# A change to a kernel

A Trainium2 kernel in raw Bass. Each change is traced through the code before it is run; then its result is given, and at the end why.

## The inputs

From the reference program:

~~~python
D_MODEL = 1024
BATCH = 1
SEQ = 1024
DEPTH = 1
DEC_BATCH = 8
DEC_SEQ = 1
PAST_LEN = 256
PAGE_SIZE = 128
N_HEADS = 8
HEAD_DIM = 64
ATT_WIDTH = N_HEADS * HEAD_DIM
IDX_HEADS = 4
IDX_DIM = 64
TOPK_MAX = 256
Q_BLOCK = 128
N_BUCKETS = 32
MAX_DISTANCE = 128
SSM_WIDTH = 512
GROUP = 16
N_GROUPS = SSM_WIDTH // GROUP
STATE_DIM = 64
DT_MIN = 0.001
DT_MAX = 0.1
D_FF = 4 * D_MODEL
CONV_W = 3
EPS = 1e-6
SPLITS = (ATT_WIDTH, ATT_WIDTH, ATT_WIDTH, IDX_HEADS * IDX_DIM, IDX_DIM, IDX_HEADS, SSM_WIDTH, D_MODEL, D_MODEL)
IN_WIDTH = sum(SPLITS)
kernel_name = "dsa_s5_gated_hybrid_step"
~~~

The reference program's inputs, by name, type and shape:

~~~text
x_prompt: float32 [1, 1024, 1024]
x_sample: float32 [8, 1, 1024]
cache_k: float32 [1, 20, 128, 8, 64]
cache_v: float32 [1, 20, 128, 8, 64]
cache_kidx: float32 [1, 20, 128, 64]
state_ssm_re: float32 [1, 8, 32, 64]
state_ssm_im: float32 [1, 8, 32, 64]
state_conv: float32 [1, 8, 2, 8192]
page_table: int32 [8, 2]
rel_bias: float32 [32, 8]
w_in: float32 [1, 1024, 4420]
g_pre_mix: float32 [1, 1024]
g_post_mix: float32 [1, 1024]
lam_re: float32 [1, 32, 64]
lam_im: float32 [1, 32, 64]
log_dt: float32 [1, 32]
b_re: float32 [1, 32, 64, 16]
b_im: float32 [1, 32, 64, 16]
c_re: float32 [1, 32, 16, 64]
c_im: float32 [1, 32, 16, 64]
d_skip: float32 [1, 512]
w_glu: float32 [1, 512, 512]
b_glu: float32 [1, 512]
w_att_out: float32 [1, 512, 1024]
w_ssm_out: float32 [1, 512, 1024]
w_o: float32 [1, 1024, 1024]
g_pre_ffn: float32 [1, 1024]
g_post_ffn: float32 [1, 1024]
w_up: float32 [1, 1024, 8192]
conv_w: float32 [1, 3, 8192]
conv_b: float32 [1, 8192]
w_down: float32 [1, 4096, 1024]
~~~

## The kernel

This version passes the check below. Parts that the changes do not touch are left out, as marked.

~~~python
# ... lines 1 to 4 stand in the diff
from concourse import mybir
ALU = mybir.AluOpType
ACT = mybir.ActivationFunctionType
AX = mybir.AxisListType
F32 = mybir.dt.float32
F32R = mybir.dt.float32r
I32 = mybir.dt.int32
P = 128
D = 1024
KD = D // P
NP = 1024
NS = 8
T = NP + NS
NT = NP // P
TILES = [(i * P, P) for i in range(NT)] + [(NP, NS)]
CH = T // 3
BANK = 512
H, HD = 8, 64
AW = H * HD
# ... lines 24 to 26 left out
SK = PAST + 1
STOPK = SK // 4
NB = 32
SW, GC, NG, ST = 512, 16, 32, 64
L = 8
NC = NP // L
# ... lines 33 to 35 left out
LATE_ROUNDS = 12
TAKEN = -3.4e38
HIDE = -1.0e30
Q0, K0, V0, QI0, KI0, U0, GA0, GS0 = 0, 512, 1024, 1536, 1792, 1860, 2372, 3396
def split3(pe, out, wh, wl, xh, xl, first, last):
    pe.matmul(out, wh, xh, start=first, stop=False)
# ... lines 42 to 50 stand in the diff
def thirds(ps, slot, m=P):
    return ps[0:m, 3 * slot:3 * slot + 3, 0:CH]
def as_thirds(ap):
    return ap.rearrange("p (c t) -> p c t", c=3)
def newton_rstd(dve, rstd, std, var, done, base=0):
    dve.reciprocal(rstd[:, :], std[:, :]).then_inc(done, 1)
# ... lines 57 to 65 left out
def phase_norm(nc, g):
    with ExitStack() as ctx:
        sb = lambda n, s, d=F32: ctx.enter_context(nc.sbuf_tensor(n, s, d))
# ... lines 69 to 77 left out
        sem = g.sem
# ... lines 79 to 83 left out
        xn_done, turned, hi_done, lo_done = (sem("n_" + s) for s in ("xn_done", "turned", "hi_done", "lo_done"))
        block = ctx.enter_context(nc.Block())
        @block.sync
        def _(sp):
            xv = g.x_prompt.rearrange("b (i p) d -> p (b i) d", p=P)
            sp.dma_start(gain[:, :], g.g_pre_mix.partition_broadcast(P)).then_inc(gain_in, 16)
            sp.dma_start(g.ident[:, :], g.c_ident).then_inc(ident_in, 16)
            for q, (a, b) in enumerate(groups):
# ... lines 92 to 95 left out
        def _(act):
# ... lines 97 to 113 left out
            for i, (t0, n) in enumerate(TILES):
# ... lines 115 to 119 left out
                act.wait_ge(turned, i + 1)
                act.activation(g.hT_h[:, :, t0:t0 + n],
                               psf[:, (i % 2) * 1024:(i % 2) * 1024 + 1024].rearrange(
                                   "p (k t) -> p k t", k=KD)[:, :, 0:n], ACT.Copy).then_inc(hi_done, 1)
        @block.vector
        def _(dve):
# ... lines 126 to 133 left out
            def low_part(i):
                t0, n = TILES[i]
                dve.wait_ge(hi_done, i + 1)
                dve.tensor_tensor(g.hT_l[:, :, t0:t0 + n],
                                  psf[:, (i % 2) * 1024:(i % 2) * 1024 + 1024].rearrange(
                                      "p (k t) -> p k t", k=KD)[:, :, 0:n],
                                  g.hT_h[:, :, t0:t0 + n].bitcast(F32), ALU.subtract).then_inc(lo_done, 1)
            for i, (_, n) in enumerate(TILES):
                for q, (a, _) in enumerate(groups):
                    if i == a:
                        norms(q)
                if i >= 2:
                    dve.wait_ge(turned, i - 1)
# ... lines 147 to 152 left out
        def _(pe):
            pe.wait_ge(ident_in, 16)
            for i, (_, n) in enumerate(TILES):
# ... lines 156 to 158 left out
                for k in range(KD):
                    o = (i % 2) * 1024 + k * P
                    mm = pe.transpose(psf[:, o:o + n], xn[0:n, i % 2, k * P:(k + 1) * P], g.ident[0:n, 0:n])
                mm.then_inc(turned, 1)
def phase_project(nc, g):
    with ExitStack() as ctx:
        sb = lambda n, s, d=F32: ctx.enter_context(nc.sbuf_tensor(n, s, d))
        ps, sem = g.ps, g.sem
        wst = sb("j_wst", [P, 2, KD, P])
        wh = sb("j_wh", [P, 2, KD, P], F32R)
        wl = sb("j_wl", [P, 2, KD, P], F32R)
# ... lines 170 to 192 left out
        s_done, rel_done, acc_done, dve_step = (sem("j_" + s) for s in ("s_done", "rel_done", "acc_done", "dve_step"))
# ... lines 194 to 202 left out
        def scores_of(u):
            return [s for s in range(4 * (u - SU), 4 * (u - SU) + 4) if 0 <= s < len(scores)]
# ... lines 205 to 207 left out
        def _(sp):
# ... lines 209 to 232 left out
            def tok_store(n):
# ... lines 234 to 236 left out
                if kind == "u":
                    dst = g.d_u.rearrange("(k l) c -> k l c", l=L)[:, :, m * P:(m + 1) * P]
                else:
                    dst = outs[kind][0].rearrange("(i p) c -> p i c", p=P)[:, :, m * P:(m + 1) * P]
                sp.dma_start(dst, tok[:, n % 2, :, :]).then_inc(tok_out[n % 2], 16)
                if m == 3:
                    q = n // 4
                    sp.wait_ge(sam_copied, q + 1)
                    dst = g.d_us if kind == "u" else outs[kind][1]
                    sp.dma_start(dst, tok_s[:, q, :]).then_inc(sam_out, 16)
# ... lines 247 to 267 left out
        def _(pool):
# ... lines 269 to 277 left out
            for n in range(len(tail)):
# ... lines 279 to 286 left out
                pool.tensor_copy(kvs[:, n // 4, n % 4, :], ring[:, u % 2, NP:T]).then_inc(kvs_done, 1)
        @block.scalar
        def _(act):
            def high(u, s, n, half):
                act.wait_ge(w_in[s], half)
                if not isinstance(u, int) or u >= 2:
                    act.wait_ge(unit_done, u - 1)
                act.activation(wh[:, s, :, 0:n], wst[:, s, :, 0:n], ACT.Copy).then_inc(w_hi, 1)
            def relu(s):
                i, _ = scores[s]
                n = (i + 1) * P
                act.wait_ge(s_done, s + 1)
# ... lines 299 to 307 left out
            for u in range(NLEAD):
                col, n, kind = units[u]
                for s in scores_of(u)[0:2]:
# ... lines 311 to 313 left out
                for s in scores_of(u)[2:]:
# ... lines 315 to 321 left out
                dst = {"qi": lambda: g.qiT[:, u, :], "kw": lambda: g.kwT[:, :], "q": lambda: g.qT[:, u - 3, :]}[kind]()
                if kind == "kw":
                    act.activation(as_thirds(g.kiT2[ID:P, :]), thirds(ps, u % 2, ID), ACT.Copy)
                act.activation(as_thirds(dst), thirds(ps, u % 2, n), ACT.Copy).then_inc(evac, 1)
# ... lines 326 to 365 left out
        def _(dve):
# ... lines 367 to 372 left out
            def top_rounds(n, last):
                while n > 0 and at[0] <= last:
# ... lines 375 to 390 left out
            for s, (i, h) in enumerate(scores):
# ... lines 392 to 404 left out
                top_rounds(2, i if h == JH - 1 else i - 1)
            top_rounds(10 ** 6, NT - 1)
        @block.tensor
        def _(pe):
            def unit(u, s, n):
# ... lines 410 to 422 stand in the diff
                if s >= 1:
                    pe.wait_ge(rel_done, s)
                else:
                    pe.wait_ge(kw_copied, 2)
                r = (h % 2) * ID
                keys = g.kwT if h % 2 == 0 else g.kiT2
                for c in range(0, (i + 1) * P, BANK):
                    n = min(BANK, (i + 1) * P - c)
                    mm = pe.matmul(psf[:, 6 * BANK + c:6 * BANK + c + n], g.qiT[r:r + ID, h // 2, i * P:(i + 1) * P],
                                   keys[r:r + ID, c:c + n], start=True, stop=True)
                mm.then_inc(s_done, 1)
            g.par.turn_lambda(pe, g)
            for u in range(NLEAD):
# ... lines 436 to 438 left out
                if u == 3:
                    pe.wait_ge(g.par.c_copied, 2)
                    pe.wait_ge(evac, 3)
                    for i, (t0, n) in enumerate(TILES):
                        o = (6 if i < 7 else 7) * BANK + (i if i < 7 else i - 7) * 68
                        mm = pe.transpose(psf[0:n, o:o + 68], g.kwT[:, t0:t0 + n], g.ident[0:68, 0:68])
# ... lines 445 to 448 left out
            def turn(n):
                u = TAIL0 + n
                kind = tail[n][2]
                pe.wait_ge(evac, u + 1)
                if n >= 1:
                    pe.wait_ge(tok_copied, n)
                    if n % 4 == 0:
                        pe.wait_ge(sam_copied, n // 4)
                else:
                    pe.wait_ge(rel_done, len(scores))
                for i in range(NT):
                    src = ring[:, u % 2, i:NP:L] if kind == "u" else ring[:, u % 2, i * P:(i + 1) * P]
                    o = 6 * BANK + i * P
                    mm = pe.transpose(psf[:, o:o + P], src, g.ident[:, :])
                mm.then_inc(tok_turned, 1)
                if n % 4 == 3:
                    pe.wait_ge(tok_copied, n + 1)
                    pe.wait_ge(kvs_done, kvs_count(n))
                    for m in range(4):
                        mm = pe.transpose(ps[0:NS, 6, m * P:(m + 1) * P], kvs[:, n // 4, m, :], g.ident[:, :])
                    mm.then_inc(sam_turned, 1)
            for n in range(len(tail)):
                u = TAIL0 + n
                unit(u, u % 2, P)
                if n:
                    turn(n - 1)
            turn(len(tail) - 1)
def over(ap, n):
    return ap.unsqueeze(len(ap.shape)).broadcast_to([*ap.shape, n])
# ... lines 478 to 480 left out
class SsmParameters:
    def __init__(self, nc, stack, sem):
        sb = lambda n, s, d=F32: stack.enter_context(nc.sbuf_tensor("r_" + n, s, d, side="right"))
# ... lines 484 to 507 left out
    def load_small(self, sp, g):
        for q, src in enumerate((g.lam_re, g.lam_im)):
            for half in range(2):
                sp.dma_start(self.lam_st[:, q, half, :], src).then_inc(self.par_in, 16)
# ... lines 512 to 516 left out
    def load_large(self, sp, g):
        for dst, lo_, hi_ in ((self.b_x, g.b_re, g.b_im), (self.b_s, g.b_im, g.b_re)):
            sp.dma_start(dst[0:ST, :, :], lo_.rearrange("g p c -> p g c")).then_inc(self.bc_in, 16)
            sp.dma_start(dst[ST:P, :, :], hi_.rearrange("g p c -> p g c")).then_inc(self.bc_in, 16)
        for q, (lo_, hi_) in enumerate(((g.c_re, g.c_im), (g.c_im, g.c_re))):
            for half, src in enumerate((lo_, hi_)):
                sp.dma_start(self.c_st[:, q, :, half * ST:(half + 1) * ST],
                             src.rearrange("(a g) c p -> (g c) a p", a=4)).then_inc(self.bc_in, 16)
    def sines(self, act):
        act.wait_ge(self.dve_par, 1)
        act.activation(self.value(8), self.value(6), ACT.Sin).then_inc(self.act_par, 1)
        act.activation(self.value(9), self.value(6), ACT.Sin, scale=0.5).then_inc(self.act_par, 1)
    def turn_lambda(self, pe, g):
        ps = g.ps
        pe.wait_ge(self.par_in, 16 * 8)
        for q in range(2):
            mm = pe.transpose(ps[:, 6, q * NG:(q + 1) * NG], self.lam_st[:, q, :, :].rearrange("g a p -> g (a p)"),
                              g.ident[0:NG, 0:NG])
        mm.then_inc(self.lam_turned, 1)
    def turn_c(self, pe, g):
        ps = g.ps
        pe.wait_ge(self.bc_in, 16 * 8)
        pe.wait_ge(self.lam_copied, 1)
        for q in range(2):
            for a in range(4):
                mm = pe.transpose(ps[:, 7 - q, a * P:(a + 1) * P], self.c_st[:, q, a, :], g.ident[:, :])
        mm.then_inc(self.c_turned, 1)
    def discretise(self, dve, g):
        ps, steps = g.ps, [0]
# ... lines 546 to 619 left out
        for dst, bank in ((self.c_x, 7), (self.c_s, 6)):
# ... lines 621 to 650 left out
def phase_ssm(nc, g):
    GB, NBATCH = 8, NG // 8
    US0 = 32
    with ExitStack() as ctx:
        sb = lambda n, s, d=F32: ctx.enter_context(nc.sbuf_tensor("s_" + n, s, d))
        ps, sem0 = g.ps, g.sem
        sem = lambda n: sem0("s_" + n)
# ... lines 658 to 668 left out
        kt, us_grp = low[0:GC, :, :, :], low[US0:US0 + NS, :, :, :]
# ... lines 670 to 688 left out
        y_done, y_gelu, y_turned, y_copied, last_turned, last_copied, last_out = (
            sem(n) for n in ("y_done", "y_gelu", "y_turned", "y_copied", "last_turned", "last_copied", "last_out"))
# ... lines 691 to 694 left out
        def _(sp):
# ... lines 696 to 703 left out
            for q, parts in enumerate(((g.state_re, g.state_im), (g.state_im, g.state_re))):
                for half, src in enumerate(parts):
                    rows = src.rearrange("s g p -> (s g) p").rearrange("(t r) p -> r t p", r=P)
                    sp.dma_start(st[:, :, q, half * ST:(half + 1) * ST], rows).then_inc(st_in, 16)
            sp.wait_ge(zeroed, 1)
            for b in range(NBATCH):
# ... lines 710 to 712 left out
                if b >= 2:
                    sp.wait_ge(y_done, b - 1)
                for l in range(L):
                    sp.dma_start(mi[l * GC:(l + 1) * GC, b % 2, :, l * GC:P],
                                 kt[:, :, 0:L - l, :].rearrange("c g l d -> c g (l d)")).then_inc(mi_in[b % 2], 16)
# ... lines 718 to 725 left out
        def _(pool):
# ... lines 727 to 746 left out
            def output_weights(b):
                gs, s = slice(b * GB, (b + 1) * GB), b % 2
                if b >= 2:
                    pool.wait_ge(y_done, b - 1)
# ... lines 751 to 754 left out
            def skip_weights(b):
# ... lines 756 to 759 left out
                pool.tensor_tensor(kt[:, :, 0, :], kt[:, :, 0, :], skip[:, :, :], ALU.add).then_inc(kt_ready, 1)
# ... lines 761 to 775 left out
        def _(act):
# ... lines 777 to 782 left out
            def u_copy(b):
                act.wait_ge(u_turned, b + 1)
                if b >= 2:
                    act.wait_ge(y_done, b - 1)
# ... lines 787 to 797 left out
            for b in range(NBATCH):
# ... lines 799 to 814 left out
                act.wait_ge(y_done, b + 1)
# ... lines 816 to 824 left out
                act.activation(g.gT[:, b, NP:T], ps[:, 7, 0:NS], ACT.Copy).then_inc(y_copied, 1)
# ... lines 826 to 829 left out
        def _(dve):
# ... lines 831 to 860 left out
            for b in range(NBATCH):
# ... lines 862 to 874 left out
                if b:
                    dve.wait_ge(y_done, b)
# ... lines 877 to 893 left out
        def _(pe):
# ... lines 895 to 921 left out
            for b in range(NBATCH):
# ... lines 923 to 963 left out
                mm.then_inc(y_done, 1)
                pe.wait_ge(y_gelu, b + 1)
                for l in range(L):
                    pe.transpose(psf[:, l * P:(l + 1) * P], y[:, l, :], g.ident[:, :])
                pe.transpose(ps[:, 7, 0:NS], ys[:, :], g.ident[0:NS, 0:NS]).then_inc(y_turned, 1)
            pe.wait_ge(x1_ready, 1)
            pe.transpose(ps[0:NG, 4, 0:P], x_last[:, :], g.ident[:, :])
            for t in range(2):
                mm = pe.transpose(ps[:, 5, t * P:(t + 1) * P],
                                  x1[:, 4 * t:4 * t + 4, :].rearrange("p s g -> p (s g)"), g.ident[:, :])
# ... lines 974 to 980 left out
def phase_glu(nc, g):
    with ExitStack() as ctx:
        sb = lambda n, s, d=F32: ctx.enter_context(nc.sbuf_tensor("l_" + n, s, d))
        ps, sem = g.ps, lambda n: g.sem("l_" + n)
        wst = sb("wst", [P, 4, SW])
        wh, wl = sb("wh", [P, 4, SW], F32R), sb("wl", [P, 4, SW], F32R)
        xh, xl = sb("xh", [P, 4, T], F32R), sb("xl", [P, 4, T], F32R)
# ... lines 988 to 1009 left out
        def _(act):
# ... lines 1011 to 1019 left out
            act.activation(xh[:, 0:2, :], g.gT[:, 0:2, :], ACT.Copy).then_inc(x_hi, 1)
            act.wait_ge(w_in, 16)
            act.activation(wh[:, :, :], wst[:, :, :], ACT.Copy).then_inc(w_hi, 1)
            act.activation(xh[:, 2:4, :], g.gT[:, 2:4, :], ACT.Copy).then_inc(x_hi, 1)
            for h in range(H):
# ... lines 1025 to 1027 left out
                act.activation(drow[:, h % 2, :], ps[:, 6 + h % 2, 0:DIST], ACT.Copy, scale=8.0).then_inc(d_copied, 1)
# ... lines 1029 to 1031 left out
        def _(dve):
            dve.wait_ge(c_in, 32)
            dve.tensor_copy(rel_rep[:, :, :], over(rel_t[:, :], P)).then_inc(rel_ready, 1)
            dve.wait_ge(x_hi, 1)
            dve.tensor_tensor(xl[:, 0:2, :], g.gT[:, 0:2, :], xh[:, 0:2, :].bitcast(F32), ALU.subtract).then_inc(x_lo, 1)
            dve.wait_ge(w_hi, 1)
            dve.tensor_tensor(wl[:, :, :], wst[:, :, :], wh[:, :, :].bitcast(F32), ALU.subtract).then_inc(w_lo, 1)
            dve.wait_ge(x_hi, 2)
            dve.tensor_tensor(xl[:, 2:4, :], g.gT[:, 2:4, :], xh[:, 2:4, :].bitcast(F32), ALU.subtract).then_inc(x_lo, 1)
# ... lines 1041 to 1046 left out
        def _(pe):
            pe.wait_ge(c_in, 32)
            pe.wait_ge(rel_ready, 1)
            for m in range(4):
# ... lines 1051 to 1057 left out
                if m:
                    project(pe, ps, m % 2, wh[:, :, cs], wl[:, :, cs], xh, xl, 4).then_inc(done, 1)
                    continue
                pe.wait_ge(w_lo, 1)
                for a in (0, 2):
                    pe.wait_ge(x_lo, a // 2 + 1)
                    mm = project(pe, ps, 0, wh[:, a:a + 2, cs], wl[:, a:a + 2, cs], xh[:, a:a + 2, :], xl[:, a:a + 2, :], 2,
                                 first=a == 0, last=a == 2)
                mm.then_inc(done, 1)
def phase_attention(nc, g):
    with ExitStack() as ctx:
# ... lines 1069 to 1075 stand in the diff
        nci = sb("nci", [P, P])
        mask01 = sb("mask01", [P, P + 2 * P])
        b31 = sb("b31", [P, H])
# ... lines 1079 to 1100 stand in the diff
        def bank(t):
            return TB + t % TRING
        @block.sync
        def _(sp):
            table = g.d_bias[:, P - 1:P - 1 + P * (DIST - 1)].rearrange("h (p m) -> p h m", m=DIST - 1)
# ... lines 1106 to 1109 left out
            sp.dma_start(vv[:, :, :], g.v_prompt.rearrange("(i p) c -> p i c", p=P)).then_inc(v_in, 16)
# ... lines 1111 to 1119 left out
        def _(pool):
            def mask_bias(n, e):
                i, m = divmod(n, 4)
                w, near = (i + 1) * P, min(2 * P, (i + 1) * P)
                if n:
                    pool.wait_ge(l_done, 2 * n + e - 1)
                if m == 0 and w > near:
                    if i == NT - 1:
                        pool.wait_ge(late, 2 * LATE_ROUNDS + 1)
# ... lines 1129 to 1139 stand in the diff
            mask_bias(0, 1)
            for n in range(NPAIR):
# ... lines 1142 to 1149 stand in the diff
                k, w = 2 * n + e, (n // 4 + 1) * P
# ... lines 1151 to 1179 stand in the diff
            dve.memset(mask01[:, P:2 * P], 0.0)
            dve.tensor_scalar(mask01[:, 0:P], nci[:, :], HIDE, None, ALU.mult)
            dve.tensor_scalar(mask01[:, 2 * P:3 * P], nci[:, :], HIDE, None, ALU.mult).then_inc(m_ready, 1)
            dve.tensor_scalar(b31[:, :], b31[:, :], 8.0, None, ALU.mult).then_inc(m_ready, 1)
            dve.wait_ge(m_ready, 2)
            dve.wait_ge(t_in, 16 * 2)
            dve.tensor_tensor(t8[:, :, :], t8[:, :, :], over(b31[:, :], 2 * P), ALU.subtract).then_inc(t_ready, 1)
            def logits(n, e):
# ... lines 1188 to 1195 stand in the diff
                dve.wait_ge(l_done, k + 1)
                dve.tensor_scalar(nmx[:, k:k + 1], mx[:, k:k + 1], -1.0, None, ALU.mult).then_inc(nmx_done, 1)
            def recip(n, e):
# ... lines 1199 to 1216 stand in the diff
                dve.max(m8[:, :], sc).then_inc(late, 1)
                dve.wait_ge(late, 2 * k + 1)
                dve.match_replace(out=sc, in_to_replace=m8[:, :], in_values=sc, imm_value=TAKEN).then_inc(late, 1)
                dve.wait_ge(late, 2 * k + 2)
# ... lines 1221 to 1240 stand in the diff
        def _(pe):
            def scores(n):
                i, m = divmod(n, 4)
                w = (i + 1) * P
                if n:
                    pe.wait_ge(l_done, 2 * n)
                for c in range(0, w, BANK):
                    nc_ = min(BANK, w - c)
                    for e in range(2):
                        r = e * HD
                        mm = pe.matmul(psf[:, e * 1024 + c:e * 1024 + c + nc_], g.qT[r:r + HD, m, i * P:(i + 1) * P],
                                       g.kT[r:r + HD, m, c:c + nc_], start=True, stop=True)
                        if c + nc_ == w:
                            mm.then_inc(s_done, 1)
            def turn(n):
                for f in range(1 + (n // 4 >= 4)):
# ... lines 1257 to 1292 stand in the diff
        sb = lambda n, s, d=F32: ctx.enter_context(nc.sbuf_tensor("a_" + n, s, d))
        ps, sem = g.ps, lambda n: g.sem("a_" + n)
        psf = ps[:, :, :].rearrange("p b c -> p (b c)")
        kk, vv = sb("k", [P, 2, 2, AW]), sb("v", [P, NS, 2, AW])
        vs = sb("vs", [NS, AW])
# ... lines 1298 to 1311 left out
        lg, dmsk = sb("lg", [BH, SK]), sb("dmsk", [BH, SK])
        mx, nmx, den, rden = (sb(n, [BH, 1]) for n in ("mx", "nmx", "den", "rden"))
# ... lines 1314 to 1325 left out
        k_turned, k_copied, lg_done, msk_done, msk_ready, bias_done, bias_ready, exp_done, p_ready, p_turned, p_copied, y_done, y_own, y_summed = (
            sem(n) for n in ("k_turned", "k_copied", "lg_done", "msk_done", "msk_ready", "bias_done", "bias_ready",
                             "exp_done", "p_ready", "p_turned", "p_copied", "y_done", "y_own", "y_summed"))
        dv, nmx_done, kc = sem("dve_step"), sem("nmx_done"), sem("kcol")
        block = ctx.enter_context(nc.Block())
        @block.sync
        def _(sp):
            for n, (dst, src) in enumerate(((own[:, :], g.c_own), (ownT32[:, :], g.c_own32), (ownT64[:, :], g.c_own64),
                                            (jsel[ID:ID + JH, :], g.c_jsel), (rel_t[:, :], g.rel_bias),
                                            (onehot[:, :], g.c_onehot_s), (hsel[:, :], g.c_headsel))):
                sp.dma_start(dst, src).then_inc(c_in, 16)
# ... lines 1337 to 1345 left out
        def _(pool):
# ... lines 1347 to 1350 left out
            for b in range(NS):
                for q in range(2):
                    pool.dma_start(vv[:, b, q, :], g.cache_v[bass.ds(pages[2 * b + q], 1), :, :].rearrange(
                        "a p c -> p (a c)")).then_inc(v_in[b], 16)
        @block.scalar
        def _(act):
            for b in range(NS):
# ... lines 1358 to 1361 left out
                act.activation(kxT[:, b % 2, PAST:SK], g.kwT[0:ID, NP + b:NP + b + 1], ACT.Copy).then_inc(kx_copied, 1)
            for b in range(NS):
# ... lines 1364 to 1368 left out
                act.activation(kTb[:, b % 2, :, PAST:SK], g.kT[:, :, NP + b:NP + b + 1], ACT.Copy).then_inc(k_copied, 1)
            act.wait_ge(nmx_done, 1)
            act.activation(lg[:, :], lg[:, :], ACT.Exp, bias=nmx[:, 0:1], accum_out=den[:, 0:1]).then_inc(exp_done, 1)
# ... lines 1372 to 1379 left out
        def _(dve):
# ... lines 1381 to 1387 left out
            for j in range(JH):
                r = (j % 2) * ID
                dve.tensor_copy(qmf[:, j:j + (NS * JH + JH) * (NS - 1) + 1:NS * JH + JH], g.qiT[r:r + ID, j // 2, NP:T])
            for h in range(H):
                r = (h % 2) * HD
                q = qb[r:r + HD, h // 2, :, :].rearrange("p b n -> p (b n)")
                ins = dve.tensor_copy(q[:, h:h + (BH + H) * (NS - 1) + 1:BH + H], g.qT[r:r + HD, h // 2, NP:T])
# ... lines 1395 to 1415 left out
            dve.tensor_scalar(nmx[:, :], mx[:, :], -1.0, None, ALU.mult).then_inc(nmx_done, 1)
# ... lines 1417 to 1419 left out
            dve.tensor_scalar(pself[:, :], ownT64[:, :], lg[:, PAST:SK], None, ALU.mult).then_inc(p_ready, 1)
            dve.wait_ge(y_done, 1)
            dve.tensor_tensor(yb[:, :].rearrange("p (h c) -> p h c", h=H), ps[0:BH, 1, :].rearrange("p (h c) -> p h c", h=H),
                              over(hsel[:, :], HD), ALU.mult).then_inc(y_own, 1)
# ... lines 1424 to 1428 left out
        def _(pe):
            pe.wait_ge(setup, 1)
            pe.wait_ge(c_in, 16 * 7)
            pe.matmul(ps[0:NS * JH, 7, 0:NS], jsel[ID:ID + JH, :], g.kwT[ID:ID + JH, NP:T], start=True, stop=True).then_inc(w_done, 1)
# ... lines 1433 to 1475 left out
            pe.transpose(ps[0:NS, 0, 2 * BH:3 * BH], pself[:, :], g.ident[0:BH, 0:BH]).then_inc(p_turned, 1)
# ... lines 1477 to 1483 left out
            mm.then_inc(y_done, 1)
# ... lines 1485 to 1490 left out
def phase_merge(nc, g):
    with ExitStack() as ctx:
        sb = lambda n, s, d=F32: ctx.enter_context(nc.sbuf_tensor("m_" + n, s, d))
        ps, sem = g.ps, lambda n: g.sem("m_" + n)
        wst = sb("wst", [P, 2, 8, P])
        wh, wl = sb("wh", [P, 2, 8, P], F32R), sb("wl", [P, 2, 8, P], F32R)
# ... lines 1497 to 1518 left out
        def _(pool):
            for m in range(8):
                s = m % 2
                pool.wait_ge(w_hi, m + 1)
                pool.tensor_tensor(wl[:, s, :, :], wst[:, s, :, :], wh[:, s, :, :].bitcast(F32), ALU.subtract).then_inc(w_lo, 1)
        @block.scalar
        def _(act):
            for m in range(9):
                if m < 8:
# ... lines 1528 to 1530 left out
                    act.activation(wh[:, m % 2, :, :], wst[:, m % 2, :, :], ACT.Copy).then_inc(w_hi, 1)
# ... lines 1532 to 1550 left out
        def _(pe):
            for m in range(8):
                s = m % 2
                pe.wait_ge(w_lo, m + 1)
                for q, (xh, xl) in enumerate(((g.ya_h, g.ya_l), (g.ys_h, g.ys_l))):
                    if m:
                        pe.wait_ge(prod, 2 * m - 1 + q)
                    project(pe, ps, q, wh[:, s, 4 * q:4 * q + 4, :], wl[:, s, 4 * q:4 * q + 4, :], xh, xl, 4).then_inc(done, 1)
def phase_out(nc, g):
    with ExitStack() as ctx:
        sb = lambda n, s, d=F32: ctx.enter_context(nc.sbuf_tensor("o_" + n, s, d))
        ps, sem = g.ps, lambda n: g.sem("o_" + n)
        psf = ps[:, :, :].rearrange("p b c -> p (b c)")
        wst = sb("wst", [P, 2, D])
        wh, wl = sb("wh", [P, KD, D], F32R), sb("wl", [P, KD, D], F32R)
# ... lines 1566 to 1573 left out
        w_hi, w_lo, g_in, done, z_done, ss_done, var_done, std_done, r_done, x2_done, xn_done, turned, hi_done, lo_done = (
            sem(n) for n in ("w_hi", "w_lo", "g_in", "done", "z_done", "ss_done", "var_done", "std_done", "r_done",
# ... lines 1576 to 1588 left out
        def _(sp):
# ... lines 1590 to 1607 left out
            for i, (t0, n) in enumerate(TILES):
                if i >= 2:
                    store(i - 2)
                src = g.x_prompt.rearrange("b t d -> (b t) d")[t0:t0 + n, :] if i < NT else \
                    g.x_sample.rearrange("b t d -> (b t) d")
                sp.dma_start(x[0:n, i % 2, :], src).then_inc(x_in[i % 2], 16)
# ... lines 1614 to 1619 left out
        def _(pool):
            for k in range(KD):
                pool.wait_ge(w_hi, k + 1)
                pool.tensor_tensor(wl[:, k, :], wst[:, k % 2, :], wh[:, k, :].bitcast(F32), ALU.subtract).then_inc(w_lo, 1)
        @block.scalar
        def _(act):
            for k in range(KD):
                act.wait_ge(w_in[k % 2], 16 * (k // 2 + 1))
                act.activation(wh[:, k, :], wst[:, k % 2, :], ACT.Copy).then_inc(w_hi, 1)
# ... lines 1629 to 1636 left out
            def high(i):
                t0, n = TILES[i]
                act.wait_ge(turned, i + 1)
                act.activation(g.xT_h[:, :, t0:t0 + n], psf[:, 4 * BANK:6 * BANK].rearrange(
                    "p (k t) -> p k t", k=KD)[:, :, 0:n], ACT.Copy).then_inc(hi_done, 1)
# ... lines 1642 to 1664 left out
        def _(dve):
# ... lines 1666 to 1674 left out
            def low(i):
                t0, n = TILES[i]
                dve.wait_ge(hi_done, i + 1)
                dve.tensor_tensor(g.xT_l[:, :, t0:t0 + n], psf[:, 4 * BANK:6 * BANK].rearrange(
                    "p (k t) -> p k t", k=KD)[:, :, 0:n], g.xT_h[:, :, t0:t0 + n].bitcast(F32), ALU.subtract).then_inc(lo_done, 1)
# ... lines 1680 to 1690 left out
            for i in range(9):
# ... lines 1692 to 1701 left out
                if i:
                    dve.wait_ge(turned, i)
# ... lines 1704 to 1711 left out
        def _(pe):
            def turn(i):
                n = rows(i)
                pe.wait_ge(xn_done, i + 1)
                if i:
                    pe.wait_ge(lo_done, i)
                for k in range(KD):
                    o = 4 * BANK + k * P
                    mm = pe.transpose(psf[:, o:o + n], xn[0:n, k * P:(k + 1) * P], g.ident[0:n, 0:n])
                mm.then_inc(turned, 1)
# ... lines 1722 to 1749 left out
def phase_ffn(nc, g):
    with ExitStack() as ctx:
        sb = lambda n, s, d=F32: ctx.enter_context(nc.sbuf_tensor("f_" + n, s, d))
        ps, sem = g.ps, lambda n: g.sem("f_" + n)
        wst = sb("wst", [P, 2, 8 * P])
        wh, wl = sb("wh", [P, 2, 8 * P], F32R), sb("wl", [P, 2, 8 * P], F32R)
# ... lines 1756 to 1774 left out
        def _(sp):
            def load(j, s, it, q):
                if not isinstance(j, int) or j >= 2:
                    sp.wait_ge(w_lo, j - 1)
                if q < 4:
                    src = up_v[:, :, bass.ds(up_cols(it, q), P)]
                    dst = wst[:, s, :].rearrange("p (k n) -> p k n", k=KD)
                else:
                    src = down_v[:, bass.ds((it - 1) * 2, 2), (q - 4) * BANK:(q - 3) * BANK]
                    dst = wst[:, s, :].rearrange("p (k n) -> p k n", k=2)
                sp.dma_start(dst, src).then_inc(w_in[s], 16)
# ... lines 1786 to 1799 left out
        def _(pool):
            def low(j, s):
                pool.wait_ge(w_hi, j + 1)
                pool.tensor_tensor(wl[:, s, :], wst[:, s, :], wh[:, s, :].bitcast(F32), ALU.subtract).then_inc(w_lo, 1)
            def keep_cols(it, q):
# ... lines 1805 to 1807 left out
                pool.tensor_copy(keep[:, :, tile], up[:, q % 2, NP:NP + 10].unsqueeze(2)).then_inc(kept_cols, 1)
# ... lines 1809 to 1825 left out
        def _(act):
            def high(it, q):
# ... lines 1828 to 1840 left out
                act.activation(wh[:, s, :], wst[:, s, :], ACT.Copy).then_inc(w_hi, 1)
# ... lines 1842 to 1893 left out
        def _(dve):
# ... lines 1895 to 1905 left out
            def product(it, r, par):
                m = it * 2 + r
                dve.wait_ge(gelu, m + 1)
                dve.wait_ge(conv, m * 2 + 2)
                dve.tensor_tensor(acc[:, 0, :], acc[:, 0, :], acc[:, 1, :], ALU.mult).then_inc(prod, 1)
# ... lines 1911 to 1947 left out
        def _(pe):
# ... lines 1949 to 1982 left out
            for r in range(10):
                bank, o = (6 + r // 4, (r % 4) * P) if r < 8 else (0, (r - 8) * P)
                mm = pe.transpose(ps[0:FT, bank, o:o + P], keep[:, r, :], g.ident[:, :])
            mm.then_inc(k_turned, 1)
def phase_final(nc, g):
    with ExitStack() as ctx:
        sb = lambda n, s, d=F32: ctx.enter_context(nc.sbuf_tensor("y_" + n, s, d))
        ps, sem = g.ps, lambda n: g.sem("y_" + n)
# ... lines 1991 to 1997 left out
        g_in, turned, ss_done, var_done, std_done, r_done, y_scaled, y_done = (
# ... lines 1999 to 2003 left out
        def _(sp):
            sp.dma_start(gain[:, :], g.g_post_ffn.partition_broadcast(P)).then_inc(g_in, 16)
            def store(i):
                t0, n = TILES[i]
                sp.wait_ge(y_done, i + 1)
                dst = g.y_prompt[t0:t0 + n, :] if i < NT else g.y_sample
# ... lines 2010 to 2130 left out
    def sem(name):
        taken.append(nc.alloc_semaphore(name))
        return taken[-1]
    g.sem = sem
# ... lines 2135 to 2137 left out
        g.ps = ctx.enter_context(nc.psum_tensor("ps", [P, 8, BANK], F32))
        g.ident = place(ctx, "ident", [P, P])
# ... lines 2140 to 2202 left out
def kernel(**inputs):
# ... lines 2204 to 2210 left out
    outs = {n: nc.dram_tensor("out_" + n, shape, F32, kind="ExternalOutput").ap() for n, shape, _ in _OUTS}
# ... lines 2212 to 2214 left out
~~~

## The check

Each version is built for the chip and then run in the instruction-level simulator with its race detector on. The run must end, and the outputs must be finite and agree with the reference within bounds. A version can fail by a data race, a semaphore race, a deadlock, NaN or inf, wrong values, a read of memory that it has not written, or a refusal by the build. The simulator fills memory that was never written with NaN and refuses most reads of bytes that still belong to an earlier tile.

## Change 1, to the kernel above

~~~diff
--- before.py
+++ after.py
@@ -1,4 +1,5 @@
 from contextlib import ExitStack
+import itertools
 import math
 import numpy as np
 import concourse.bass as bass
@@ -42,9 +43,9 @@
     pe.matmul(out, wh, xl, start=False, stop=False)
     return pe.matmul(out, wl, xh, start=False, stop=last)
 def project(pe, ps, slot, wh, wl, xh, xl, kt, m=P, first=True, last=True):
-    for k in range(kt):
-        for n, (w, x) in enumerate(((wh, xh), (wh, xl), (wl, xh))):
-            for c in range(3):
+    for c in range(3):
+        for k in range(kt):
+            for n, (w, x) in enumerate(((wh, xh), (wh, xl), (wl, xh))):
                 mm = pe.matmul(ps[0:m, 3 * slot + c, 0:CH], w[:, k, 0:m], x[:, k, c * CH:(c + 1) * CH],
                                start=(first and k == 0 and n == 0), stop=(last and k == kt - 1 and n == 2))
     return mm
@@ -410,13 +411,13 @@
                 pe.wait_ge(w_lo, u + 1)
                 if not isinstance(u, int) or u >= 2:
                     pe.wait_ge(evac, u - 1)
-                for k in range(KD):
-                    if isinstance(u, int) and k % 2 == 0 and k // 2 < len(scores_of(u)):
-                        score(scores_of(u)[k // 2])
+                for c, k in itertools.product(range(3), range(KD)):
+                    step = c * KD + k
+                    if isinstance(u, int) and step % 6 == 0 and step // 6 < len(scores_of(u)):
+                        score(scores_of(u)[step // 6])
                     for q, (w, x) in enumerate(((wh, g.hT_h), (wh, g.hT_l), (wl, g.hT_h))):
-                        for c in range(3):
-                            mm = pe.matmul(ps[0:n, 3 * s + c, 0:CH], w[:, s, k, 0:n], x[:, k, c * CH:(c + 1) * CH],
-                                           start=(k == 0 and q == 0), stop=(k == KD - 1 and q == 2))
+                        mm = pe.matmul(ps[0:n, 3 * s + c, 0:CH], w[:, s, k, 0:n], x[:, k, c * CH:(c + 1) * CH],
+                                       start=(k == 0 and q == 0), stop=(k == KD - 1 and q == 2))
                 mm.then_inc(unit_done, 1)
             def score(s):
                 i, h = scores[s]
@@ -1069,7 +1070,7 @@
         sb = lambda n, s, d=F32: ctx.enter_context(nc.sbuf_tensor("t_" + n, s, d))
         ps, sem = g.ps, lambda n: g.sem("t_" + n)
         psf = ps[:, :, :].rearrange("p b c -> p (b c)")
-        NLG = 6
+        NLG = 4
         NPAIR = NT * H // 2
         TB, TRING, YB = 4, 3, 7
         vv = sb("v", [P, NT, AW])
@@ -1079,22 +1080,33 @@
         t8 = sb("t8", [P, H, 2 * P])
         mb = sb("mb", [P, 2, NP])
         lg = sb("lg", [P, NLG, NP])
-        pt = sb("pt", [P, 2, NP])
+        pt = sb("pt", [P, 2, 2, NP])
+        rq = sb("rq", [P, 2, 2, HD])
+        yn = sb("yn", [P, 2, P])
         m8 = sb("m8", [P, 8])
         mx, nmx, den, rden = (sb(n, [P, NT * H]) for n in ("mx", "nmx", "den", "rden"))
         v_in, c_in, t_in, t_ready, m_ready, mb_done = (
             sem(n) for n in ("v_in", "c_in", "t_in", "t_ready", "m_ready", "mb_done"))
-        s_done, l_done, nmx_done, e_done, r_done, p_done, turned, y_done, yh_done, yl_done = (
-            sem(n) for n in ("s_done", "l_done", "nmx_done", "e_done", "r_done", "p_done", "turned", "y_done",
-                             "yh_done", "yl_done"))
+        s_done, l_done, nmx_done, e_done, r_done, rq_done, turned, y_done, yn_done, yh_done, yl_done = (
+            sem(n) for n in ("s_done", "l_done", "nmx_done", "e_done", "r_done", "rq_done", "turned", "y_done",
+                             "yn_done", "yh_done", "yl_done"))
         pt_done = [sem(f"pt_done{e}") for e in range(2)]
         late, tab_in, kx_in = (sem(n) for n in ("late", "tab_in", "kx_in"))
         block = ctx.enter_context(nc.Block())
         masks = [mask01[:, 0:P], mask01[:, P:3 * P]] + list(g.mask)
         halves = [(n, e, f) for n in range(NPAIR) for f in range(1 + (n // 4 >= 4)) for e in range(2)]
         turn_no = {k: t for t, k in enumerate(halves)}
+        def copier(n, e, f):
+            return 1 if (e, f) == (1, 0) else 0
         def copies(n, e, f):
-            return sum(1 for k in halves[:turn_no[n, e, f] + 1] if k[1] == e)
+            return sum(1 for k in halves[:turn_no[n, e, f] + 1] if copier(*k) == copier(n, e, f))
+        def half(n, e, f):
+            js = blocks(n, f)
+            return pt[:, n % 2, e, js[0] * P:(js[-1] + 1) * P], ps[:, bank(turn_no[n, e, f]), 0:len(js) * P]
+        def y_cols(n):
+            return ps[:, YB, (n % 2) * 2 * P:(n % 2) * 2 * P + P]
+        def r_cols(n):
+            return ps[:, YB, (n % 2) * 2 * P + P:(n % 2) * 2 * P + 2 * P]
         def blocks(n, f):
             i = n // 4
             return range(4 * f, min(i + 1, 4 * f + 4))
@@ -1129,11 +1141,6 @@
                     pool.tensor_copy(mb[:, e, 0:w - near], masks[i][:, 0:w - near])
                 pool.tensor_tensor(mb[:, e, w - near:w], masks[i][:, w - near:w], t8[:, 2 * m + e, 2 * P - near:],
                                    ALU.add).then_inc(mb_done, 1)
-            def scale(n, e):
-                k, w = 2 * n + e, (n // 4 + 1) * P
-                pool.wait_ge(r_done, k + 1)
-                pool.tensor_scalar(lg[:, k % NLG, 0:w], lg[:, k % NLG, 0:w], rden[:, k:k + 1], None,
-                                   ALU.mult).then_inc(p_done, 1)
             pool.wait_ge(m_ready, 2)
             pool.wait_ge(t_ready, 1)
             mask_bias(0, 0)
@@ -1142,8 +1149,10 @@
                 if n + 1 < NPAIR:
                     mask_bias(n + 1, 0)
                     mask_bias(n + 1, 1)
-                scale(n, 0)
-                scale(n, 1)
+                pool.wait_ge(r_done, 2 * n + 2)
+                if n >= 2:
+                    pool.wait_ge(y_done, n - 1)
+                pool.tensor_copy(rq[:, n % 2, :, :], over(rden[:, 2 * n:2 * n + 2], HD)).then_inc(rq_done, 1)
         @block.scalar
         def _(act):
             def probs(n, e):
@@ -1151,29 +1160,28 @@
                 act.wait_ge(nmx_done, k + 1)
                 act.activation(lg[:, k % NLG, 0:w], lg[:, k % NLG, 0:w], ACT.Exp,
                                bias=nmx[:, k:k + 1], accum_out=den[:, k:k + 1]).then_inc(e_done, 1)
-            def pt_copy(n, f):
-                js = blocks(n, f)
-                t = turn_no[n, 0, f]
-                act.wait_ge(turned, t + 1)
-                if f == 0 and n:
-                    act.wait_ge(y_done, n)
-                act.activation(pt[:, 0, js[0] * P:(js[-1] + 1) * P], ps[:, bank(t), 0:len(js) * P],
-                               ACT.Copy).then_inc(pt_done[0], 1)
+            def pt_copy(n, e, f):
+                dst, src = half(n, e, f)
+                act.wait_ge(turned, turn_no[n, e, f] + 1)
+                if n >= 2:
+                    act.wait_ge(y_done, n - 1)
+                act.activation(dst, src, ACT.Copy).then_inc(pt_done[0], 1)
             def y_high(n):
                 i, m = divmod(n, 4)
-                act.wait_ge(y_done, n + 1)
-                act.activation(g.ya_h[:, m, i * P:(i + 1) * P], ps[:, YB, 0:P], ACT.Copy).then_inc(yh_done, 1)
-            for n in range(NPAIR + 3):
+                act.wait_ge(yn_done, n + 1)
+                act.activation(g.ya_h[:, m, i * P:(i + 1) * P], yn[:, n % 2, :], ACT.Copy).then_inc(yh_done, 1)
+            for n in range(NPAIR + 4):
                 if n < NPAIR:
                     probs(n, 0)
-                if n >= 3:
-                    y_high(n - 3)
-                if 2 <= n < NPAIR + 2:
-                    pt_copy(n - 2, 0)
+                if 1 <= n < NPAIR + 1:
+                    pt_copy(n - 1, 0, 0)
                 if n < NPAIR:
                     probs(n, 1)
-                if 2 <= n < NPAIR + 2 and (n - 2) // 4 >= 4:
-                    pt_copy(n - 2, 1)
+                if 1 <= n < NPAIR + 1 and (n - 1) // 4 >= 4:
+                    pt_copy(n - 1, 0, 1)
+                    pt_copy(n - 1, 1, 1)
+                if 3 <= n < NPAIR + 3:
+                    y_high(n - 3)
         @block.vector
         def _(dve):
             dve.wait_ge(c_in, 32)
@@ -1188,8 +1196,8 @@
                 k, w = 2 * n + e, (n // 4 + 1) * P
                 dve.wait_ge(s_done, k + 1)
                 dve.wait_ge(mb_done, k + 1)
-                if n >= 3:
-                    dve.wait_ge(turned, turn_no[n - 3, e, 1 if (n - 3) // 4 >= 4 else 0] + 1)
+                if n >= 2:
+                    dve.wait_ge(turned, turn_no[n - 2, e, 1 if (n - 2) // 4 >= 4 else 0] + 1)
                 dve.tensor_tensor_reduce(out=lg[:, k % NLG, 0:w], in0=psf[:, e * 1024:e * 1024 + w],
                                          in1=mb[:, e, 0:w], scale=0.125, scalar=-3.0e38, op0=ALU.add, op1=ALU.max,
                                          accum_out=mx[:, k:k + 1]).then_inc(l_done, 1)
@@ -1199,18 +1207,23 @@
                 k = 2 * n + e
                 dve.wait_ge(e_done, k + 1)
                 dve.reciprocal(rden[:, k:k + 1], den[:, k:k + 1]).then_inc(r_done, 1)
-            def pt_copy(n, f):
-                js = blocks(n, f)
-                t = turn_no[n, 1, f]
-                dve.wait_ge(turned, t + 1)
-                if f == 0 and n:
-                    dve.wait_ge(y_done, n)
-                dve.tensor_copy(pt[:, 1, js[0] * P:(js[-1] + 1) * P], ps[:, bank(t), 0:len(js) * P]).then_inc(pt_done[1], 1)
+            def pt_copy(n):
+                dst, src = half(n, 1, 0)
+                dve.wait_ge(turned, turn_no[n, 1, 0] + 1)
+                if n >= 2:
+                    dve.wait_ge(y_done, n - 1)
+                dve.tensor_copy(dst, src).then_inc(pt_done[1], 1)
+            def y_norm(n):
+                dve.wait_ge(y_done, n + 1)
+                if n >= 2:
+                    dve.wait_ge(yh_done, n - 1)
+                    dve.wait_ge(yl_done, n - 1)
+                dve.tensor_tensor(yn[:, n % 2, :], y_cols(n), r_cols(n), ALU.mult).then_inc(yn_done, 1)
             def y_low(n):
                 i, m = divmod(n, 4)
                 dve.wait_ge(yh_done, n + 1)
                 o = g.ya_h[:, m, i * P:(i + 1) * P]
-                dve.tensor_tensor(g.ya_l[:, m, i * P:(i + 1) * P], ps[:, YB, 0:P], o.bitcast(F32),
+                dve.tensor_tensor(g.ya_l[:, m, i * P:(i + 1) * P], yn[:, n % 2, :], o.bitcast(F32),
                                   ALU.subtract).then_inc(yl_done, 1)
             def late_round(k):
                 sc = g.mask[NT - 3]
@@ -1221,20 +1234,19 @@
                 if k == LATE_ROUNDS - 1:
                     dve.tensor_scalar(sc, sc, -3.2e38, HIDE, ALU.is_gt, ALU.mult).then_inc(late, 1)
                     dve.wait_ge(late, 2 * k + 3)
-            for n in range(NPAIR + 3):
+            for n in range(NPAIR + 4):
                 if n < NPAIR:
                     logits(n, 0)
                     logits(n, 1)
-                if n >= 3:
-                    y_low(n - 3)
-                if 2 <= n < NPAIR + 2:
-                    pt_copy(n - 2, 0)
+                if 1 <= n < NPAIR + 1:
+                    pt_copy(n - 1)
                 if n < NPAIR:
                     recip(n, 0)
-                if 2 <= n < NPAIR + 2 and (n - 2) // 4 >= 4:
-                    pt_copy(n - 2, 1)
-                if n < NPAIR:
                     recip(n, 1)
+                if 2 <= n < NPAIR + 2:
+                    y_norm(n - 2)
+                if n >= 4:
+                    y_low(n - 4)
                 if 0 <= n - (NPAIR - 6 - LATE_ROUNDS) < LATE_ROUNDS:
                     late_round(n - (NPAIR - 6 - LATE_ROUNDS))
         @block.tensor
@@ -1257,36 +1269,39 @@
                     for e in range(2):
                         k, t = 2 * n + e, turn_no[n, e, f]
                         if f == 0:
-                            pe.wait_ge(p_done, k + 1)
+                            pe.wait_ge(e_done, k + 1)
                         if t >= TRING:
                             was = halves[t - TRING]
-                            pe.wait_ge(pt_done[was[1]], copies(*was))
+                            pe.wait_ge(pt_done[copier(*was)], copies(*was))
                         for q, j in enumerate(blocks(n, f)):
                             mm = pe.transpose(ps[:, bank(t), q * P:(q + 1) * P], lg[:, k % NLG, j * P:(j + 1) * P],
                                               g.ident[:, :])
                         mm.then_inc(turned, 1)
             def weigh(n):
                 i, m = divmod(n, 4)
-                last = 1 if i >= 4 else 0
-                for e in range(2):
-                    pe.wait_ge(pt_done[e], copies(n, e, last))
+                for f in range(1 + (i >= 4)):
+                    for e in range(2):
+                        pe.wait_ge(pt_done[copier(n, e, f)], copies(n, e, f))
                 if n == 0:
                     pe.wait_ge(v_in, 16)
-                else:
-                    pe.wait_ge(yl_done, n)
+                if n >= 2:
+                    pe.wait_ge(yn_done, n - 1)
+                pe.wait_ge(rq_done, n + 1)
+                pe.matmul(r_cols(n), rq[:, n % 2, :, :].rearrange("p e d -> p (e d)"), g.ident[:, :], start=True, stop=True)
                 for j in range(i + 1):
                     for e in range(2):
                         r, h = e * HD, 2 * m + e
-                        mm = pe.matmul(ps[r:r + HD, YB, 0:P], vv[:, j, h * HD:(h + 1) * HD],
-                                       pt[:, e, j * P:(j + 1) * P], start=(j == 0), stop=(j == i), skip_group_check=True)
+                        mm = pe.matmul(y_cols(n)[r:r + HD, :], vv[:, j, h * HD:(h + 1) * HD],
+                                       pt[:, n % 2, e, j * P:(j + 1) * P], start=(j == 0), stop=(j == i),
+                                       skip_group_check=True)
                 mm.then_inc(y_done, 1)
-            for n in range(NPAIR + 3):
+            for n in range(NPAIR + 2):
                 if n < NPAIR:
                     scores(n)
-                if n >= 3:
-                    weigh(n - 3)
-                if 2 <= n < NPAIR + 2:
-                    turn(n - 2)
+                if n >= 2:
+                    weigh(n - 2)
+                if 1 <= n < NPAIR + 1:
+                    turn(n - 1)
 def phase_sample(nc, g):
     BH = NS * H
     with ExitStack() as ctx:
~~~

### Trace

1. Hunks in the diff's order.
- An import of `itertools` is added.
- `project`: c becomes the outermost loop, over banks 3*slot+c.
- `unit`: the same reorder, with scores placed by `step % 6`.
- Attention buffers: `NLG` 6 to 4, `pt` doubled, new `rq` and `yn`, semaphores `rq_done` and `yn_done` replacing `p_done`. Helpers `copier`, `half`, `y_cols` and `r_cols` are new; the last two lie in bank 7.
- Pool: `scale` is removed and a broadcast copy of `rden` into `rq` is added.
- ACT: `pt_copy(n, e, f)`, `y_high` from `yn`, new loop offsets.
- DVE: `logits` waits on the turn of n-2. `pt_copy(n)`, `y_norm` and `y_low` from `yn` come with a new loop order.
- PE: `turn` waits on `e_done`; `weigh` adds the r matmul; weighing lags by 2 and turning by 1.

2. `project` and `unit`. Each bank c still gets `start` only at k=0, n=0 and `stop` at k=7 (or kt-1), n=2. Banks are now completed one after another. The last `mm` is c=2, and the Trainium skill (TensorE) states that matmuls complete in program order, so one increment suffices. In glu's split call, the second half has `first=False`, so every bank's bits from the first half stand. Scores fall at steps 0, 6, 12 and 18 of 24, four as before, and they write banks 6 and 7, while the unit writes banks 0..5. Closed.

3. Space. `lg` falls by 2*4096 bytes, `pt` rises by 2*4096, `rq` adds 2*2*64*4 = 1024 and `yn` adds 2*128*4 = 1024. Net +2048 bytes per partition. The total cannot be formed from the printed lines.

4. `lg` ring. k%4 repeats after two pairs. `logits(n)` waits `turned` for the last half of n-2 with the same e, so PE has read the slot. For n=2, e=0: `turn_no[0,0,0]+1` = 1. The turn of 0 runs in PE trip 1, after `scores(1)`, whose wait is `l_done` 2, met by `logits(0)`. No cycle.

5. Transposed halves. For i<4 the copiers are ACT for (0,0) and DVE for (1,0). For i>=4 ACT also takes (0,1) and (1,1). `copies` counts halves by copier in `halves` order. ACT issues (0,0), (0,1), (1,1), the same order. The ring of three banks 4..6: at n=16, (16,1,1) reuses the bank of (16,0,0), which ACT copies in trip 17 after `probs(17,0)`. That needs `logits(17,0)`, hence `scores(17)`, issued in PE trip 17 before `turn(16)`. Closed. `pt` slot n%2 is rewritten after `y_done` n-1, which is `weigh(n-2)`. Closed.

6. `rq`. The copy waits `r_done` 2n+2, both reciprocals, and slot reuse waits `y_done` n-1. The matmul gives `rq.T @ ident`: row e*64+d holds `rden` of head e for each query column, the layout of y. `weigh` waits `rq_done` n+1. Values are right by construction.

7. Is `y_norm` free to run when DVE reaches it? Its lines are:
`dve.wait_ge(y_done, n + 1)`, then for n >= 2 `dve.wait_ge(yh_done, n - 1)` and `dve.wait_ge(yl_done, n - 1)`.
The only increment of `yl_done` is in `y_low`, on the same DVE stream. The loop has:
`if 2 <= n < NPAIR + 2: y_norm(n - 2)` and, below it, `if n >= 4: y_low(n - 4)`.
DVE trips:
- Trip 2: `y_norm(0)`, with no yl wait.
- Trip 3: `y_norm(1)`, with no yl wait.
- Trip 4: `y_norm(2)` waits `yl_done` >= 1. The first `y_low` is `y_low(0)`, in trip 4 after it.
`yl_done` is 0 at that point, since trips 0 to 3 call no `y_low`.

8. Could anything else raise it? `y_high` on ACT raises only `yh_done`. Pool and PE do not raise `yl_done` in their printed attention bodies; Pool's raises `mb_done` and `rq_done`, and PE's raises `s_done`, `turned` and `y_done`. The name is created once under the prefix `t_`. DVE's own queue cannot pass a blocked wait to reach `y_low(0)`: the Trainium skill (PSUM, on sequencer instructions) describes the VectorE queue as strict FIFO. The wait can therefore never be met. The general form agrees: `y_norm(m)` in trip m+2 needs `y_low(m-2)`, which is issued later in that same trip.

9. Does the run reach trip 4? `yh_done` 1 comes from ACT's `y_high(0)` in trip 3 after `yn_done` 1. Trip 4's `logits(4)` needs `turned` of pair 2, issued in PE trip 3 after `weigh(1)`. `weigh(1)` needs `pt_done` of pair 1 and `rq_done` 2, both supplied by earlier trips. `recip(4, e)` needs `probs(4, e)`, in ACT trip 4, whose middle `pt_copy(3,0,0)` needs `turn(3)` in PE trip 4. That trip's `weigh(2)` needs `yn_done` 1, supplied in DVE trip 2. All are available. DVE then stands at `yl_done` >= 1, and the other engines starve behind it.

10. Remaining places. `y_norm` reads `y_cols(n)` and `r_cols(n)`, both PSUM. The Trainium skill (PSUM) says a VectorE instruction may take at most one PSUM tensor input, and the second reads as zeros without an error. This is an illegal operand for the chip, and whether the builder refuses it is not shown. The pairs n and n+1 also share bank 7: `weigh(n)` waits only `yn_done` n-1, so it may write bank 7 while `y_norm(n-1)` reads it. A bank conflict is possible.

11. Weighing. The cyclic wait of step 7 holds on every schedule. A refusal for two PSUM inputs would come earlier, but rests on an unseen check, since the quoted rule speaks of silent zeros. On a chip, the bank 7 overlap depends on timing. The forecast is a hang, with DVE stopped before the `y_norm(2)` multiply.

Verdict before the run: it deadlocks (chance of passing: 3 in 100).

### Result

The version was refused by the build.

~~~text
AssertionError: tensor_tensor: in0 and in1 cannot both be in PSUM; an instruction reads at most one non-scalar input from PSUM (copy one to SBUF first)
  line 2180, in build: phase_attention(nc, g)
  line 1185, in phase_attention: @block.vector
  line 1247, in _: y_norm(n - 2)
  line 1221, in y_norm: dve.tensor_tensor(yn[:, n % 2, :], y_cols(n), r_cols(n), ALU.mult).then_inc(yn_done, 1)
~~~

## Trying a fix

Step 10 found it: at line 1221, reached from line 1247, `y_norm` gives `tensor_tensor` both `y_cols(n)` and `r_cols(n)` in PSUM, and the builder refuses. One must pass through SBUF. Step 7's circular `yl_done` wait and step 10's bank 7 overlap are mended too.

~~~diff
--- before.py
+++ after.py
@@ -1169,5 +1169,5 @@
             def y_high(n):
                 i, m = divmod(n, 4)
-                act.wait_ge(yn_done, n + 1)
+                act.wait_ge(yn_done, 2 * n + 2)
                 act.activation(g.ya_h[:, m, i * P:(i + 1) * P], yn[:, n % 2, :], ACT.Copy).then_inc(yh_done, 1)
             for n in range(NPAIR + 4):
@@ -1219,5 +1219,7 @@
                     dve.wait_ge(yh_done, n - 1)
                     dve.wait_ge(yl_done, n - 1)
-                dve.tensor_tensor(yn[:, n % 2, :], y_cols(n), r_cols(n), ALU.mult).then_inc(yn_done, 1)
+                dve.tensor_copy(yn[:, n % 2, :], r_cols(n)).then_inc(yn_done, 1)
+                dve.wait_ge(yn_done, 2 * n + 1)
+                dve.tensor_tensor(yn[:, n % 2, :], y_cols(n), yn[:, n % 2, :], ALU.mult).then_inc(yn_done, 1)
             def y_low(n):
                 i, m = divmod(n, 4)
@@ -1244,8 +1246,8 @@
                     recip(n, 0)
                     recip(n, 1)
+                if n >= 4:
+                    y_low(n - 4)
                 if 2 <= n < NPAIR + 2:
                     y_norm(n - 2)
-                if n >= 4:
-                    y_low(n - 4)
                 if 0 <= n - (NPAIR - 6 - LATE_ROUNDS) < LATE_ROUNDS:
                     late_round(n - (NPAIR - 6 - LATE_ROUNDS))
@@ -1285,6 +1287,6 @@
                 if n == 0:
                     pe.wait_ge(v_in, 16)
-                if n >= 2:
-                    pe.wait_ge(yn_done, n - 1)
+                if n:
+                    pe.wait_ge(yn_done, 2 * n)
                 pe.wait_ge(rq_done, n + 1)
                 pe.matmul(r_cols(n), rq[:, n % 2, :, :].rearrange("p e d -> p (e d)"), g.ident[:, :], start=True, stop=True)
~~~

The multiply now reads one PSUM operand and the `yn` slot, after its copy is counted. `yn_done` rises twice per pair, so ACT waits 2n+2 and `weigh(n)` waits 2n, which `y_norm(n-1)` supplies one trip earlier. `y_low(n-4)` now precedes `y_norm(n-2)`, so `yl_done` can be met. No tensor or semaphore is added. The main risk is a later fault that the refusal hid, such as a group check on the new bank 7 matmul. Chance of passing: 84 in 100.

The patched version passed the check.

The pass confirms that the patched version builds, ends and agrees with the reference; it was not run on a chip. The patch cures the fault: one multiply input now lies in SBUF. No run tested the `y_low` move or the stronger `weigh` wait alone. That wait keeps the matmuls of `weigh(n)` from writing bank 7 while `y_norm(n-1)` reads it. The alternating columns keep the bytes of the two pairs apart, but on the chip two engines may not access one bank in the same partitions at once, even at different columns. The printed lines show no other place to mend.

## Why change 1 failed

The deciding rule is the builder's limit of one non-scalar PSUM input per instruction, which the PSUM page of the Trainium skill also gives for VectorE. Before the change, Pool's `scale` applied `rden` to `lg` in SBUF, and `y_low` paired its PSUM slice with `g.ya_h` in SBUF.

The second fault follows another rule: a wait on an engine's stream cannot be met by an increment that only the same stream issues later. No run met it.

On a chip. The build refuses this version, so no program exists and nothing reaches a chip.

The trace in hindsight. Step 10 found the pair and the limit of one PSUM input. Step 11 then set it aside as resting "on an unseen check" and ranked the hang first. That ranking was wrong: the check lists a refusal by the build among the ways to fail, the operand pair breaks a limit the trace itself cited, and a build refusal precedes every wait.

The recount of steps 7 to 9 holds: the circular `yl_done` wait is real in the code, but no run reached it. The patched version lacks it, since `y_low(n - 4)` now precedes `y_norm(n - 2)`.

The possible bank 7 overlap of step 10, also not run, is gone too: `weigh` now has `if n:` with `pe.wait_ge(yn_done, 2 * n)`. With two increments per pair, `y_norm(n - 1)` has finished before bank 7 is written.

To carry over. When a change gives a VectorE instruction two tensor inputs, resolve each input to its tensor and count those in PSUM; a pointer scalar does not count. If there are two, rank the build's refusal ahead of any hang or race found in the same code.
